# A change to a kernel

A Trainium2 kernel in Tile. Each change is traced through the code before it is run; then its result is given, and at the end why.

## The inputs

From the reference program:

~~~python
D_MODEL = 1024
BATCH = 1
SEQ = 2048
DEPTH = 1
DEC_BATCH = 8
DEC_SEQ = 16
PAST_LEN = 512
CHUNK = 64
Q_BLOCK = 128
EPS = 1e-6
D_SSD = 512
SSD_HEAD_DIM = 64
N_SSD_HEADS = D_SSD // SSD_HEAD_DIM
N_SSD_GROUPS = 2
SSD_HEADS_PER_GROUP = N_SSD_HEADS // N_SSD_GROUPS
D_STATE = 128
SSD_CONV_W = 4
SSD_CONV_DIM = D_SSD + 2 * N_SSD_GROUPS * D_STATE
D_FOX = 512
FOX_HEAD_DIM = 64
N_FOX_HEADS = D_FOX // FOX_HEAD_DIM
FOX_SCALE = FOX_HEAD_DIM ** -0.5
D_MIX = D_SSD + D_FOX
IN_COLS = D_SSD + SSD_CONV_DIM + N_SSD_HEADS + 3 * D_FOX + N_FOX_HEADS
D_FF = 2816
FFN_CONV_W = 3
kernel_name = 'hymba_ssd_fox_convffn_stream_step'
_drawn_inputs = setup_inputs
def setup_inputs(seed: int = 0) -> dict:
    key = jax.random.key(seed)
    ks = jax.random.split(key, 24)
    f32 = jnp.float32
    nrm = lambda k, shape, s=1.0: jax.random.normal(k, shape, f32) * s
    dt0 = jnp.exp(jax.random.uniform(ks[12], (DEPTH, N_SSD_HEADS), f32) * (math.log(0.1) - math.log(0.001)) + math.log(0.001))
    return {
        'x_prompt': nrm(ks[0], (BATCH, SEQ, D_MODEL)),
        'x_sample': nrm(ks[1], (DEC_BATCH, DEC_SEQ, D_MODEL)),
        'cache_fox_k': nrm(ks[2], (DEPTH, DEC_BATCH, PAST_LEN, N_FOX_HEADS, FOX_HEAD_DIM)),
        'cache_fox_v': nrm(ks[3], (DEPTH, DEC_BATCH, PAST_LEN, N_FOX_HEADS, FOX_HEAD_DIM)),
        'cache_fox_logf': jax.nn.log_sigmoid(nrm(ks[4], (DEPTH, DEC_BATCH, PAST_LEN, N_FOX_HEADS)) + 3.0),
        'state_ssd': nrm(ks[5], (DEPTH, DEC_BATCH, N_SSD_HEADS, SSD_HEAD_DIM, D_STATE), 0.5),
        'state_ssd_conv': nrm(ks[6], (DEPTH, DEC_BATCH, SSD_CONV_W - 1, SSD_CONV_DIM)),
        'state_ffn_conv': nrm(ks[7], (DEPTH, DEC_BATCH, FFN_CONV_W - 1, 2 * D_FF)),
        'norm1_g': 1.0 + nrm(ks[8], (DEPTH, D_MODEL), 0.02),
        'w_in': nrm(ks[9], (DEPTH, D_MODEL, IN_COLS), D_MODEL ** -0.5),
        'ssd_conv_w': nrm(ks[10], (DEPTH, SSD_CONV_W, SSD_CONV_DIM), SSD_CONV_W ** -0.5),
        'ssd_conv_b': nrm(ks[11], (DEPTH, SSD_CONV_DIM), 0.02),
        'ssd_dt_bias': dt0 + jnp.log(-jnp.expm1(-dt0)),
        'ssd_a_log': jnp.log(jax.random.uniform(ks[13], (DEPTH, N_SSD_HEADS), f32, 1.0, 16.0)),
        'ssd_d': 1.0 + nrm(ks[14], (DEPTH, N_SSD_HEADS), 0.1),
        'ssd_norm_g': 1.0 + nrm(ks[15], (DEPTH, D_SSD), 0.02),
        'fox_f_bias': jax.random.uniform(ks[16], (DEPTH, N_FOX_HEADS), f32, 1.0, 5.0),
        'w_out': nrm(ks[17], (DEPTH, D_MIX, D_MODEL), D_MIX ** -0.5),
        'norm2_g': 1.0 + nrm(ks[18], (DEPTH, D_MODEL), 0.02),
        'w_up': nrm(ks[19], (DEPTH, D_MODEL, 2 * D_FF), D_MODEL ** -0.5),
        'ffn_conv_w': nrm(ks[20], (DEPTH, FFN_CONV_W, 2 * D_FF), FFN_CONV_W ** -0.5),
        'ffn_conv_b': nrm(ks[21], (DEPTH, 2 * D_FF), 0.02),
        'w_down': nrm(ks[22], (DEPTH, D_FF, D_MODEL), D_FF ** -0.5),
        'final_norm_g': 1.0 + nrm(ks[23], (D_MODEL,), 0.02),
    }
def setup_inputs(seed=0):
    import zlib
    import numpy as np
    out = dict(_drawn_inputs(seed))
    spreads = {}
    factors = {'cache_fox_logf': 8.203,
     'ssd_norm_g': 3.718,
     'norm2_g': 2.874,
     'ffn_conv_b': 4.457,
     'final_norm_g': 8.437}
    for name, (base, spread) in spreads.items():
        noise = np.random.default_rng([zlib.crc32(name.encode()), seed]).standard_normal(out[name].shape)
        drawn = base * np.exp(spread * noise) if base else spread * noise
        out[name] = __import__('jax').numpy.asarray(drawn.astype(out[name].dtype))
    for name, factor in factors.items():
        out[name] = (out[name] * factor).astype(out[name].dtype)
    return out
~~~

## The kernel

This version passes the check below. Parts that the changes do not touch are left out, as marked.

~~~python
from contextlib import ExitStack
import concourse.bass as bass
import concourse.tile as tile
from concourse import mybir
from concourse.masks import make_identity
from concourse._compat import with_exitstack
F32 = mybir.dt.float32
F32R = mybir.dt.float32r
BF16 = mybir.dt.bfloat16
AF = mybir.ActivationFunctionType
ALU = mybir.AluOpType
AX = mybir.AxisListType
PSUM = bass.MemoryType.PSUM
DRAM = bass.MemoryType.DRAM
P = 128
D = 1024
KT = D // P
SEQ = 2048
NB = 8
# ... lines 20 to 22 left out
NTILE = TOK // P
SMP = NTILE - 1
# ... lines 25 to 27 left out
NFF = FF // P
# ... lines 29 to 31 left out
PAD1 = 4
PAD2 = 2
NPART = 4
# ... lines 35 to 40 left out
KB = 4
DQ = "sass"
YB = 9
WB = 6
XB = 1
QB = 4
PB = 5
WA = 3
# ... lines 49 to 54 left out
def hybrid_step(ctx: ExitStack, tc: tile.TileContext, i: dict, o: dict):
    nc = tc.nc
    V, S, G, T = nc.vector, nc.scalar, nc.gpsimd, nc.tensor
    dma, dW, dS, dA = ({"s": nc.sync, "a": nc.scalar, "g": nc.gpsimd}[x].dma_start for x in DQ)
    ctx.enter_context(nc.allow_non_contiguous_dma(reason="small layout moves"))
    dram = ctx.enter_context(tc.tile_pool(name="dram", bufs=1, space=DRAM))
# ... lines 61 to 67 left out
    mix_d = dram.tile([NTILE, P, KT, P], F32, name="mix_d")
# ... lines 69 to 72 left out
    const = ctx.enter_context(tc.tile_pool(name="const", bufs=1))
    ident = const.tile([P, P], F32, name="ident")
# ... lines 75 to 78 left out
    cb = B.enter_context(tc.tile_pool(name="cb", bufs=1, side="right"))
    ones = cb.tile([P, P], F32, name="ones")
    V.memset(ones, 1.0)
    g1c = cb.tile([P, KT], F32, name="g1c")
    nc.scalar.dma_start(g1c, i["g1c"])
    def split(src, hi, lo, heng, leng):
        if heng is S:
            S.copy(hi, src)
        else:
            heng.tensor_copy(hi, src)
        leng.tensor_sub(lo, src, hi.bitcast(F32))
    def split2(src, hi, lo, leng):
        S.copy(hi, src)
        m = src.shape[1] // 2
        for c in (slice(0, m), slice(m, 2 * m)):
            leng.tensor_sub(lo[:, c], src[:, c], hi[:, c].bitcast(F32))
    def rsq(ss, n):
        G.tensor_scalar(ss, ss, 1.0 / n, EPS, op0=ALU.mult, op1=ALU.add)
        G.tensor_tensor(ss, ss, mhalf[:, 0:ss.shape[1]], op=ALU.pow)
# ... lines 98 to 108 left out
    psb = B.enter_context(tc.tile_pool(name="psb", bufs=1, space=PSUM, side="right"))
    ap_ = A.enter_context(tc.tile_pool(name="a", bufs=1, reuse_waits="tile"))
    psa = A.enter_context(tc.tile_pool(name="psa", bufs=1, space=PSUM, reuse_waits="tile"))
    def at(shape, tag, bufs, dt=F32):
        return ap_.tile(shape, dt, tag=tag, name=tag, bufs=bufs)
# ... lines 114 to 117 left out
    def bt_(shape, tag, bufs, dt=F32):
        return bp.tile(shape, dt, tag=tag, name=tag, bufs=bufs)
# ... lines 120 to 125 left out
    def a_head(p):
        first = p == 0
        prev = wins_of[p - 1][-1] if p else None
        wins_of[p] = []
        todo = []
        for e, w in enumerate(part_windows(p)):
            todo.append((e, w, w[0] // P, 2, PAD1, i["xTw"][w[0] // 256]))
            if w[2]:
                todo.append((e, w, SMP, 1, PAD1 + w[1] - w[0], i["xTs"]))
        def load(e, w, c0, n, col, xsrc):
            xTs = []
            for kk in range(0, KT, 4):
                xT = at([P, 4, 256], "qk" if first and e and n == 2 else "xT", 2)
                dma(xT[:, :, :n * P], xsrc[:, kk:kk + 4])
# ... lines 140 to 170 stand in the diff
            N = n * P
            if col == PAD1:
                W = win_width(w, PAD1)
                wt = at([P, 2, KT, W], f"nT{e}", 1, F32R)
                if not e and first:
                    V.memset(wt[:, :, :, 0:PAD1].bitcast(F32), 0.0)
                else:
                    pw, pt = wins_of[p][0] if e else prev
                    ed = PAD1 + pw[1] - pw[0]
                    V.tensor_copy(wt[:, :, :, 0:PAD1], pt[:, :, :, ed - PAD1:ed].bitcast(F32))
                wins_of[p].append((w, wt))
            wt = wins_of[p][e][1]
            pr = tpt()
            for c in range(n):
                T.matmul(pr[:, c * P:(c + 1) * P], ones, dgs[c], start=True, stop=True)
            for kk in range(0, KT, 4):
                xT = xTs[kk // 4]
                for k in range(4):
# ... lines 189 to 209 stand in the diff
        xTs = load(*todo[1])
        dgs = diagonals(ss[2:4])
        yield
        yield from rows(*todo[1], xTs, dgs)
        yield
    def gates(p, dtf):
        n = 5 if p == 0 else 4
        cs = [SMP] if p == 0 else []
        t = at([P, 5, 16], "g_t", 1)
        u = at([P, 5, 16], "g_u", 1)
        s = at([P, 5, 16], "g_s", 1)
        z = at([P, 5, 16], "g_z", 1)
        ac = at([P, 5, 16], "g_a", 1)
        t, u, s, z, ac = (x[:, :n] for x in (t, u, s, z, ac))
        V.tensor_add(t, dtf[:, :n], b16[:, None, :].to_broadcast([P, n, 16]))
# ... lines 225 to 230 stand in the diff
        V.tensor_mul(z, s, s)
# ... lines 232 to 237 stand in the diff
        ld = at([P, 5, 16], "g_ld", 1)[:, :n]
        V.tensor_mul(ld[:, :, 0:8], t[:, :, 0:8], abc[:, None, :].to_broadcast([P, n, 8]))
        V.tensor_scalar_mul(ld[:, :, 8:16], t[:, :, 8:16], -1.0)
        lf = at([P, 5, 8], "g_lf", 1)[:, :n]
        V.tensor_copy(lf, ld[:, :, 8:16])
# ... lines 243 to 248 stand in the diff
        T.matmul(pc[:, 128:192], ones, ld[:, 0:4].rearrange("p c x -> p (c x)"), start=True, stop=True)
        if p == 0:
            T.matmul(pc[:, 64:80], btri, ld[:, 4], start=True, stop=True)
            T.matmul(pc[:, 192:208], blk2, ld[:, 4], start=True, stop=True)
        ct = at([P, 2, 5, 16], "g_ct", 1)[:, :, :n]
        V.tensor_copy(ct, pc[:, 0:256].rearrange("p (a c x) -> p a c x", a=2, x=16)[:, :, :n])
        tp_ = at([P, 5, 8], "g_tp", 1)[:, :n]
        V.tensor_sub(tp_, ct[:, 1, :, 0:8], ct[:, 0, :, 0:8])
        regs = [(slice(0, 4), slice(4 * p, 4 * p + 4))] + ([(slice(4, 5), slice(SMP, SMP + 1))] if p == 0 else [])
        for a, b in regs:
            V.tensor_copy(dt_t[:, b], t[:, a, 0:8])
            V.tensor_copy(acs[:, b], ct[:, 0, a, 0:8])
# ... lines 261 to 266 stand in the diff
        pr = tpt()
        T.transpose(pr[0:8 * n, 0:P], an[:, 0:8 * n], ident)
        ar = at([40, P], "g_ar", 1)
        V.tensor_copy(ar[0:8 * n], pr[0:8 * n, 0:P])
        dS(ac_d[4 * p:4 * p + 4].rearrange("c h p -> (c h) p"), ar[0:32])
        if p == 0:
            dS(ac_d[SMP], ar[32:40])
        nf = at([P, 4, 8], "g_nf", 1)
        for c in range(4):
            V.scalar_tensor_tensor(nf[:, c], ct[:, 0, c, 8:16], -1.0, car, op0=ALU.mult, op1=ALU.subtract)
            V.tensor_add(car, car, ct[:, 1, c, 8:16])
        nh = at([P, 2, 32], "g_nh", 1, F32R)
        split(nf.rearrange("p c h -> p (c h)"), nh[:, 0], nh[:, 1], V, V)
        yield
        for a in range(2):
            pr = tpt()
            for c in range(4):
                T.transpose(pr[0:8, c * P:(c + 1) * P], nh[:, a, c * 8:(c + 1) * 8].bitcast(F32), ident)
# ... lines 285 to 293 left out
        T.matmul(pd[:, 0:64], ones, dm.rearrange("p b h -> p (b h)"), start=True, stop=True)
        S.activation(decs.rearrange("p b h -> p (b h)"), pd[:, 0:64], AF.Exp)
        clf = at([P, 512], "xT", 2)
        dma(clf[:, 0:256], i["clf"])
        pc = tpt()
        T.matmul(pc[:, 0:256], tri, clf[:, 0:256], start=True, stop=True)
        T.matmul(pc[:, 256:512], ones, clf[:, 0:256], start=True, stop=True)
        lcs = pc[:, 0:256].rearrange("p (b c h) -> p b c h", c=4, h=8)
        ltt = pc[:, 256:512].rearrange("p (b c h) -> p b c h", c=4, h=8)
        snf = at([P, 512], "xt", XB)[:, 0:256].rearrange("p (b h c) -> p b h c", h=8, c=4)
# ... lines 304 to 309 left out
        split(snf.rearrange("p b h c -> p (b h c)"), snh[:, 0], snh[:, 1], V, V)
        yield
        pr = tpt()
        for a in range(4):
            T.transpose(pr[:, a * P:(a + 1) * P], snh[:, a // 2, (a % 2) * P:(a % 2 + 1) * P].bitcast(F32), ident)
# ... lines 315 to 321 left out
        V.tensor_reduce(ow, ow8, op=ALU.add, axis=AX.X)
        V.scalar_tensor_tensor(ow, ct[:, 0, 4, 8:16], -1.0, ow, op0=ALU.mult, op1=ALU.subtract)
        owh = at([P, 2, 8], "g_owh", 1, F32R)
        split(ow, owh[:, 0], owh[:, 1], V, V)
        yield
        pr = tpt()
# ... lines 328 to 343 stand in the diff
                    a = PAD1 + (c * P if c != SMP else w[1]) - w[0]
                    for k in range(KT):
                        we = wm[k // 4][:, :, k % 4]
                        T.matmul(ps[:, :n], wt[:, 0, k, a:a + P], we[:, 0, :n], start=k == 0, stop=False)
                        T.matmul(ps[:, :n], wt[:, 0, k, a:a + P], we[:, 1, :n], start=False, stop=False)
                        T.matmul(ps[:, :n], wt[:, 1, k, a:a + P], we[:, 0, :n], start=False, stop=k == KT - 1)
                        if k == KT // 2 - 1:
# ... lines 351 to 356 stand in the diff
                vt = at([P, 256], "ev", 3)
                S.copy(vt, ps[:, 0:256])
                dS(o["v"][c][:, half * 256:(half + 1) * 256], vt)
                if half == 1:
                    V.tensor_copy(dtf[:, 4 if c == SMP else c % 4], ps[:, 256:272])
            return f
        def use_z(half):
            def f(ps, c):
                th = at([P, 256], "ev", 3)
                S.activation(th, ps[:, 0:256], AF.Tanh, scale=0.5)
                zt = at([P, 256], "ev", 3)
# ... lines 368 to 385 stand in the diff
                for k in range(KT):
                    wk = wt[:, :, k, PAD1 - pad:PAD1 - pad + W]
                    T.matmul(ps[:, :W], wc[:, 0, k, :], wk[:, 0], start=k == 0, stop=False)
                    T.matmul(ps[:, :W], wc[:, 0, k, :], wk[:, 1], start=False, stop=False)
                    T.matmul(ps[:, :W], wc[:, 1, k, :], wk[:, 0], start=False, stop=k == KT - 1)
                    if k == KT // 2 - 1:
# ... lines 392 to 397 stand in the diff
            def f(ps, w, W):
                n = w[1] - w[0]
                src = ps[:, 0:n]
                cc = slice(w[0] % 512, w[0] % 512 + n)
                S.activation(sp[:, 0, cc], src, AF.Copy, scale=sc)
                V.scalar_tensor_tensor(sp[:, 1, cc], src, sc, sp[:, 0, cc].bitcast(F32), op0=ALU.mult, op1=ALU.subtract)
                if kind:
                    kf = at([P, 256], "ev", 3)
                    S.copy(kf, src)
                    dS(kT_d[pair, :, w[0]:w[1]], kf)
                if w[2]:
                    st = at([P, 256], "ev", 3)
                    S.activation(st[:, 0:P], ps[:, W - P:W], AF.Copy, scale=sc)
                    dS((o["s_fox_kT"] if kind else qs_d)[pair], st[:, 0:P])
                if w[1] % 512:
                    return
                tt = slice(w[1] - 512, w[1])
                for e in range(2):
                    h = 2 * pair + e
                    hi, lo = (sp[e * 64:(e + 1) * 64, a].bitcast(F32) for a in range(2))
                    dS((k1_d if kind else q1_d)[h, 0, :, tt], hi if kind else lo)
                    dS((k1_d if kind else q1_d)[h, 1, :, tt], lo if kind else hi)
                    dS((k2_d if kind else q2_d)[h, 0:64, tt], hi)
            return f
        def use_x(ct):
            def f(ps, w, W):
                n = w[1] - w[0]
                ac = at([P, 384], "cac", 2)
                th = at([P, 384], "cth", 2)
                off = W - PAD1
                S.activation(ac[:, :off], ps[:, PAD1:W], AF.Identity, scale=cw1[:, ct, 3:4], bias=cw1[:, ct, 4:5])
                for j in range(3):
                    V.scalar_tensor_tensor(ac[:, 0:n], ps[:, 1 + j:1 + j + n], cw1[:, ct, j:j + 1], ac[:, 0:n],
                                           op0=ALU.mult, op1=ALU.add)
                if w[2]:
                    for j in range(3):
                        a = (3 - j) * NB
                        V.scalar_tensor_tensor(ac[:, n + a:off], ps[:, PAD1 + n:W - a], cw1[:, ct, j:j + 1], ac[:, n + a:off],
                                               op0=ALU.mult, op1=ALU.add)
                    V.tensor_add(ac[:, n:n + 24], ac[:, n:n + 24], sc1[:, ct].rearrange("p t b -> p (t b)"))
                S.activation(th[:, :off], ac[:, :off], AF.Tanh)
                V.scalar_tensor_tensor(th[:, :off], th[:, :off], 1.0, ac[:, :off], op0=ALU.add, op1=ALU.mult)
                c0 = w[0] // P
                dS(xb_d[c0:c0 + 2, :, ct, :].rearrange("c p t -> p c t"), th[:, 0:256].rearrange("p (c t) -> p c t", t=P))
                if w[2]:
                    dS(xb_d[SMP, :, ct, :], th[:, 256:384])
                    V.tensor_copy(cs1[:, ct, 3:27], ps[:, W - 24:W])
# ... lines 445 to 459 stand in the diff
    def ssd_chunk(c):
        smp = c == SMP
        xb = bt_([P, 8, P], "xb", 1)
        dma(xb, xb_d[c])
        zt = bt_([P, 512], "zt", 1)
# ... lines 465 to 470 stand in the diff
        pb = pss()
        for g in range(2):
            T.transpose(pb[:, g * P:(g + 1) * P], xb[:, 4 + g], ident)
        for g in range(2):
# ... lines 475 to 478 left out
        S.copy(bt, pb[:, 0:256])
# ... lines 480 to 486 left out
        for k in range(4):
            T.transpose(px[:, k * P:(k + 1) * P], xb[:, k], ident)
# ... lines 489 to 493 left out
        G.tensor_mul(h3(xe), h3(xd), b8(te[:, c]))
        yield
        yield
        py = pss()
        for h in range(8):
            for hf in range(2):
                T.matmul(py[hf * 64:(hf + 1) * 64, h * 64:(h + 1) * 64], sg[:, h, hf * 64:(hf + 1) * 64],
# ... lines 501 to 512 left out
        else:
            for b in range(NB):
                s0 = bt_([P, 512], "k12", KB)
                dma(s0, i["s0T"][b])
# ... lines 517 to 536 left out
        V.scalar_tensor_tensor(yt, yt, 0.5, zt, op0=ALU.mult, op1=ALU.mult)
        yield
        ss = bt_([P, 2], "ss", 2)
# ... lines 540 to 543 left out
        for g in range(2):
            gs = slice(g * 256, (g + 1) * 256)
# ... lines 546 to 554 left out
    def load_k(h, kb):
        k12 = bt_([P, 2, 528], "k12", KB, F32R)
# ... lines 557 to 560 left out
    def load_ks(h, kb):
        ks = bt_([P, 512], "ks", 3, F32R)
# ... lines 563 to 580 left out
    def s_phase(h, qb, done, rest):
# ... lines 582 to 584 left out
        for kb in range(qb + 1):
            ks = load_ks(h, kb)
# ... lines 587 to 614 left out
    late, chores, exps = [], [], []
# ... lines 616 to 620 left out
    def t_phase(h, qb, q12, yl, dn):
# ... lines 622 to 635 left out
        for kb in order:
            kk = load_k(h, kb)
            vr = load_v(h, kb)
            for jj in range(4):
# ... lines 640 to 649 left out
                first = kb == qb and jj == 0
                while len(late) >= (3 if late and late[0][0] == "first" else 2):
                    kind, a, x = late.pop(0)
                    if kind == "first":
                        a.append(psb.tile([P, 512], F32, tag="pv", name="pv", bufs=1))
# ... lines 655 to 657 left out
    def t_rest():
        while late:
            kind, a, x = late.pop(0)
# ... lines 661 to 663 left out
    def attention():
        done, rest = [], []
# ... lines 666 to 673 left out
        for n, (p, h) in enumerate(heads):
# ... lines 675 to 683 left out
            nxt = size[n + 1] if n + 1 < len(heads) else 0
            for _ in t_phase(h, p, done[n], yl, dn):
                k += 1
                if chores:
                    chores.pop(0)()
                while at_s < cum + size[n] + nxt * k // size[n] + LEAD:
                    next(ahead, None)
# ... lines 691 to 693 left out
            while len(done) <= n + 1 < len(heads):
                next(ahead, None)
        t_rest()
    def sample_attention():
        ex = bt_([P, 8, NT], "yt", 1)
        keep = bt_([P, NT], "keep", 1)
        G.affine_select(ex, bh3, pattern=[[-NT, 8], [-1, NT]], compare_op=ALU.is_ge, fill=0.0, base=0, channel_multiplier=1)
# ... lines 701 to 706 left out
        G.affine_select(e3, o3[0:8], pattern=[[-1, 8], [0, NT]], compare_op=ALU.is_equal, fill=0.0, base=0, channel_multiplier=1)
# ... lines 708 to 717 left out
        dma(qTs, qs_d.rearrange("j p t -> p j t"))
        kTs = bt_([P, 4, P], "yt", 1)
        dma(kTs, o["s_fox_kT"].rearrange("j p t -> p j t"))
        qbd = bt_([P, NB, 4, 2 * NT], "q12", QB)
        V.memset(qbd, 0.0)
        for e in range(2):
            rs = slice(e * 64, (e + 1) * 64)
            for j in range(4):
                V.tensor_copy(qbd[rs, :, j, e * NT:(e + 1) * NT], qTs[rs, j].rearrange("p (t b) -> p b t", b=NB))
        for b in range(NB):
            for a in range(2):
                dma(nfb[32 * a:32 * a + 8, 0:PAST].bitcast(F32), sf_d[a, b])
                V.tensor_copy(nfb[32 * a:32 * a + 8, PAST:], nfs[:, a].rearrange("p (t b) -> p b t", b=NB)[:, b])
            kT, vc = [], []
            for a in range(2):
                kt = bt_([P, 2, PAST + NT], "k12", KB)
                dma(kt[:, :, 0:PAST], i["ckT"][b, 2 * a:2 * a + 2].rearrange("j p k -> p j k"))
                V.tensor_copy(kt[:, :, PAST:], kTs.rearrange("p j (t b) -> p j b t", b=NB)[:, 2 * a:2 * a + 2, b])
                kT += [kt[:, 0], kt[:, 1]]
            vn = bt_([NT, 512], "yl", 2)
            dma(vn, o["v"][SMP].rearrange("(t b) d -> b t d", b=NB)[b])
            for a in range(2):
# ... lines 740 to 745 stand in the diff
                for j in range(4):
                    T.matmul(ps[e][32 * j:32 * j + 32, :HW], qbd[:, b, j], kT[j][:, cc], start=True, stop=False,
                             tile_position=(0, 32 * j))
                T.matmul(ps[e][:, :HW], eh, nfb[:, cc], start=False, stop=True)
# ... lines 750 to 756 left out
            for e in range(2):
                S.activation(pr[:, e * HW:(e + 1) * HW], ps[e][:, :HW], AF.Exp, bias=nm[:, 2:3], accum_out=nm[:, 3 + e:4 + e])
# ... lines 759 to 763 left out
            for c in range(4):
                T.transpose(pk[:, c * P:(c + 1) * P], pr[:, c * P:(c + 1) * P], ident)
            pT = bt_([P, 512], "pr", PB)
            S.copy(pT, pk)
            pk = pss()
            T.transpose(pk[0:NT, 0:P], pr[:, PAST:], ident)
# ... lines 770 to 772 left out
            pz = pss()
            for c in range(5):
                for j in range(4):
                    js = slice(j * P, (j + 1) * P)
                    T.matmul(pz[32 * j:32 * j + 32, 0:P], pT[:, c * P + 32 * j:c * P + 32 * j + 32] if c < 4 else pt5[:, 32 * j:32 * j + 32],
                             vc[c][:, js] if c < 4 else vn[:, js], start=c == 0, stop=c == 4, tile_position=(0, 32 * j))
            zs = bt_([P, 64], "zs", 2)
            V.tensor_scalar_mul(zs, pz[:, 0:64], nm[:, 6:7])
            V.scalar_tensor_tensor(zs, pz[:, 64:128], nm[:, 7:8], zs, op0=ALU.mult, op1=ALU.add)
            yield
            pk = pss()
            T.transpose(pk[0:64, 0:P], zs, ident)
            V.tensor_copy(ys.rearrange("p h (t b) -> p h t b", b=NB)[:, :, :, b], pk[0:64, 0:P].rearrange("p (h t) -> p h t", t=NT))
            yield
# ... lines 787 to 793 stand in the diff
            raws[k] = op.tile([P, D], F32, tag="raw", name="raw", bufs=2)
            dma(raws[k], i["w_out"][0, k * P:(k + 1) * P, :])
        load(0)
        load(1)
# ... lines 798 to 815 stand in the diff
        def part(e, k):
            cc = slice(e * 512, (e + 1) * 512)
            T.matmul(ps[e], mx[:, 0, k], wo[k][:, 0, cc], start=k == 0, stop=False)
            T.matmul(ps[e], mx[:, 0, k], wo[k][:, 1, cc], start=False, stop=False)
            T.matmul(ps[e], mx[:, 1, k], wo[k][:, 0, cc], start=False, stop=k == KT - 1)
        with tc.issue_after(after) if after is not None else ExitStack():
            if c >= 12 and c != SMP:
                for k in range(KT):
                    for e in range(2):
                        part(e, k)
            else:
                for e in range(2):
                    for k in range(KT):
# ... lines 829 to 834 stand in the diff
        dS(h_d[c], y)
    ys_ = {}
    nwin = []
    def prep(w, early=False):
        W = win_width(w, PAD2)
        wt = nTp.tile([P, 2, KT, W], F32R, tag="nT", name="nT")
# ... lines 841 to 847 left out
        for c in win_tiles(w):
            col = PAD2 + c * P - w[0] if c != SMP else sb
            nt = tp.tile([P, D], F32, tag="nt", name="nt")
            ss = tp.tile([P, 2], F32, tag="ss", name="ss")
            if early:
                dA(nt, h_d[c])
                for e in range(2):
                    jk = tp.tile([P, 512], F32, tag="ac0", name="ac")
                    S.activation(jk, nt[:, e * 512:(e + 1) * 512], AF.Square, accum_out=ss[:, e:e + 1])
                V.tensor_add(ss[:, 0:1], ss[:, 0:1], ss[:, 1:2])
                src = nt
            else:
                src = yp.tile([P, D], F32, tag="y", name="y")
                dA(src, h_d[c])
                ys_[c] = src
                S.activation(nt, src, AF.Square, accum_out=ss[:, 0:1])
            rsq(ss[:, 0:1], D)
            V.scalar_tensor_tensor(nt, src, ss[:, 0:1], g2B, op0=ALU.mult, op1=ALU.mult)
            for kk in range(2):
                ptt = psm.tile([P, 4, P], F32, tag="mm", name="tp")
                for k in range(4):
                    T.transpose(ptt[:, k, :], nt[:, (4 * kk + k) * P:(4 * kk + k + 1) * P], ident)
                split(ptt, wt[:, 0, 4 * kk:4 * kk + 4, col:col + P], wt[:, 1, 4 * kk:4 * kk + 4, col:col + P], S, V)
        nwin.append((w, wt))
    def load_w(src):
        raw = rp.tile([P, D], F32, tag="raw", name="raw")
        dW(raw, src)
        wr = bp3.tile([P, 2, D], F32R, tag="w", name="wr", bufs=WB)
        split(raw, wr[:, 0], wr[:, 1], S, G)
        return wr
    def up(f, wg, ht, base, w, wt):
# ... lines 879 to 882 left out
        for e in range(2):
            ct = f + e * NFF
            ps = psm.tile([P, 512], F32, tag="mm", name="mm")
            wc = wg[e].rearrange("p a (k c) -> p a k c", c=P)
            mm3(ps, lambda k: wc[:, 0, k, :], lambda k: wc[:, 1, k, :], wt, W, KT)
            ac = tp.tile([P, 512], F32, tag=f"ac{e}", name="ac")
            S.activation(ac[:, :off], ps[:, PAD2:W], AF.Identity, scale=cw2[:, ct, 2:3], bias=cw2[:, ct, 3:4])
            for j in range(2):
                V.scalar_tensor_tensor(ac[:, 0:n], ps[:, j:j + n], cw2[:, ct, j:j + 1], ac[:, 0:n], op0=ALU.mult, op1=ALU.add)
# ... lines 892 to 915 left out
    def finish(c):
        y = ys_.pop(c)
        nt = tp.tile([P, D], F32, tag="nt", name="nt")
        ss = tp.tile([P, 2], F32, tag="ss", name="ss")
        S.activation(nt, y, AF.Square, accum_out=ss[:, 0:1])
# ... lines 921 to 925 left out
    def ffn_part(x):
        part = FPARTS[x]
        tiles = [c for w in part for c in win_tiles(w)]
# ... lines 929 to 969 left out
    G.affine_select(tri, ones, pattern=[[1, P]], compare_op=ALU.is_ge, fill=0.0, base=0, channel_multiplier=-1)
# ... lines 971 to 976 left out
    G.affine_select(btri, blk2, pattern=[[1, P]], compare_op=ALU.is_ge, fill=0.0, base=0, channel_multiplier=-1)
    o3 = ones.rearrange("p (b t) -> p b t", t=NT)
    bh3 = cb.tile([P, 8, NT], F32, name="bh3")
    G.affine_select(bh3, o3, pattern=[[-NT, 8], [0, NT]], compare_op=ALU.is_ge, fill=0.0, base=0, channel_multiplier=1)
    G.affine_select(bh3, bh3, pattern=[[NT, 8], [0, NT]], compare_op=ALU.is_ge, fill=0.0, base=NT - 1, channel_multiplier=-1)
    identb = cb.tile([P, P], BF16, name="identb")
    V.tensor_copy(identb, ident)
    maskT = cb.tile([P, P], BF16, name="maskT")
    V.memset(maskT, 0.0)
    G.affine_select(maskT, maskT, pattern=[[-1, P]], compare_op=ALU.is_ge, fill=NEG, base=0, channel_multiplier=1)
    cw1 = cb.tile([P, 8, 5], F32, name="cw1")
    dma(cw1, i["cw1"])
    V.tensor_scalar_mul(cw1, cw1, 0.5)
    b16 = cb.tile([P, 16], F32, name="b16")
    dma(b16[:, 0:8], i["ssd_dt_bias"][0:1, :].to_broadcast([P, 8]))
    dma(b16[:, 8:16], i["fox_f_bias"][0:1, :].to_broadcast([P, 8]))
    abc = cb.tile([P, 8], F32, name="abc")
    dma(abc, i["ssd_a_log"][0:1, :].to_broadcast([P, 8]))
    S.activation(abc, abc, AF.Exp)
    V.tensor_scalar_mul(abc, abc, -1.0)
    dbc = cb.tile([P, 8], F32, name="dbc")
    dma(dbc, i["ssd_d"][0:1, :].to_broadcast([P, 8]))
    ngB = cb.tile([P, 512], F32, name="ngB")
    dma(ngB, i["ssd_norm_g"][0:1, :].to_broadcast([P, 512]))
# ... lines 1001 to 1013 left out
    s1 = at([P, 512], "xt", XB)[:, 0:192].rearrange("p (k t b) -> p k t b", k=8, b=NB)
    dma(s1, i["st1"])
# ... lines 1016 to 1024 left out
    def constant_rows():
# ... lines 1026 to 1028 left out
        for row, v in ((q2_d[:, 64:66], 0), (q2_d[:, 66:68], 1), (k2_d[:, 66:68], 0)):
            for c in range(4):
                dma(row.rearrange("h r k -> r h k")[:, :, c * 512:(c + 1) * 512], cst[:, v:v + 1].to_broadcast([2, H, 512]))
    def chain(*gs):
        for g in gs:
            yield from g
    def chunks(*cs):
        return chain(*(ssd_chunk(c) for c in cs))
    def part_steps(p):
        body = bodies[p]
        hd = a_head(p + 1) if p + 1 < NPART else None
# ... lines 1040 to 1046 stand in the diff
            return
        next(hd)
        yield ("wait", 1)
        next(hd)
        yield ("wait", 3)
        next(hd)
        yield ("wait", 1)
        next(hd)
        bodies.append(a_body(p + 1))
        for c in bodies[p + 1]:
            if c is None:
                return
            yield c
    def out_steps():
# ... lines 1061 to 1068 stand in the diff
        nonlocal tp, op, pso
        tp = F.enter_context(tc.tile_pool(name="t3", bufs=2, reuse_waits="tile"))
# ... lines 1071 to 1085 stand in the diff
        n = hold = 0
        stage, credit = 0, 0.0
        gen = part_steps(0)
        side, given, total, cnt, side_p = None, 0, 0, 0, -1
        for u in att:
            if u is None:
                credit += 3.0
            else:
                if u != side_p:
                    for _ in side or ():
                        pass
                    side_p = u
                    f, total = sides[u]
# ... lines 1099 to 1101 left out
                while given < total * cnt // (32 * (u + 1)):
                    next(side, None)
                    given += 1
                if hold:
                    hold -= 1
                    continue
                if gen is not None:
                    start = fill[stage - 1][2] if stage else 0
# ... lines 1110 to 1115 stand in the diff
                elif isinstance(c, tuple):
                    hold = c[1]
                else:
                    credit -= c
        for _ in side:
            pass
        if gen is not None:
            for _ in gen:
                pass
    B.close()
    one = F.enter_context(tc.tile_pool(name="o3", bufs=1, side="right", reuse_waits="tile"))
    g2B = one.tile([P, D], F32, name="g2B")
    dA(g2B, i["norm2_g"][0:1, :].to_broadcast([P, D]))
    yp = F.enter_context(tc.tile_pool(name="y3", bufs=YB, side="right", reuse_waits="tile"))
    nTp = F.enter_context(tc.tile_pool(name="nT2", bufs=2, side="right", reuse_waits="tile"))
    psm = F.enter_context(tc.tile_pool(name="psm3", bufs=5, space=PSUM, side="right", reuse_waits="tile"))
    for w, cs in zip(FPARTS[0], ((11, 12, 13), (14, 15))):
        prep(w, True)
        for c in cs:
            for _ in out_proj(c, None if c >= 12 else pv_ins[-1]):
                pass
    gfB = one.tile([P, D], F32, name="gfB")
    dA(gfB, i["final_norm_g"].rearrange("(a d) -> a d", a=1).to_broadcast([P, D]))
    cw2 = one.tile([P, 2 * NFF, 4], F32, name="cw2")
    dA(cw2, i["cw2"])
    s2 = tp.tile([P, 2 * NFF, 2, NB], F32, tag="nt", name="s2")
    dA(s2, i["st2"])
# ... lines 1143 to 1151 left out
    rp = F.enter_context(tc.tile_pool(name="r3", bufs=3, reuse_waits="tile"))
# ... lines 1153 to 1157 left out
def _lay_in(x):
    import numpy as np
    x = {k: np.asarray(v) for k, v in x.items()}
    def tiles_cm(w):
        n = w.shape[1] // P
        return w.reshape(KT, P, n, P).transpose(2, 1, 0, 3)
    def tiles_tm(w):
        return w.reshape(KT, P, w.shape[1]).transpose(1, 0, 2)
    w = x["w_in"][0]
    xs = x["x_sample"].transpose(1, 0, 2).reshape(P, D)
    xp = x["x_prompt"][0]
    a = {
        "xr": np.concatenate([xp, xs]).reshape(NTILE, P, D),
        "xTw": xp.reshape(8, 256, KT, P).transpose(0, 3, 2, 1),
        "xTs": xs.reshape(P, KT, P).transpose(2, 1, 0),
        "w_cm": np.concatenate([tiles_cm(w[:, C_Q:C_K]), tiles_cm(w[:, C_K:C_V]), tiles_cm(w[:, C_X:C_DT])]).reshape(16, P, D),
        "w_tm0": tiles_tm(np.concatenate([w[:, C_V + 256:C_F], w[:, C_DT:C_Q], w[:, C_F:]], axis=1)),
        "w_tm": np.stack([tiles_tm(w[:, c:c + 256]) for c in (C_V, C_Z, C_Z + 256)]),
# ... lines 1176 to 1226 left out
~~~

## The check

Each version is built for the chip and then run in the instruction-level simulator with its race detector on. The run must end, and the outputs must be finite and agree with the reference within bounds. A version can fail by a data race, a semaphore race, a deadlock, NaN or inf, wrong values, a read of memory that it has not written, or a refusal by the build. The simulator fills memory that was never written with NaN and refuses most reads of bytes that still belong to an earlier tile. Tile gives a tile its slot at its first write; tiles of one tag take their slots in the order in which the code first writes them, while other ready work may be reordered; a deadlock over slots is found when the kernel is built. The race detector takes semaphore waits and drains, with what follows from them, as order. Queue order serves between TensorE's matmuls and transposes, except in the row-tile case below; on another engine it does not order a compute instruction's write after an earlier compute instruction's read, whatever the distance. It also counts as data races, when nothing orders them, two engines on one PSUM bank and 32-partition quadrant, reads included; two matmuls from different row tiles of one tiling mode into one bank and quadrant; and two Pool instructions in which different Q7 cores both read or both write the same 16 partitions, the cores being counted from each operand's start partition. A wait on an engine's compute instruction covers its earlier compute instructions. Most reads of SBUF or PSUM bytes last written under another tensor's name are refused, padding included.

## Change 1, to the kernel above

~~~diff
--- before.py
+++ after.py
@@ -140,31 +140,30 @@
                 xTs.append(xT)
             return xTs
         def sizes_by_columns(n, xTs):
-            sq = at([P, 2, 4, 256], "cmw", WA)
+            sq = []
             for kk in range(2):
-                S.activation(sq[:, kk, :, :n * P], xTs[kk][:, :, :n * P], AF.Square)
+                sq.append(bt_([P, 4 * 264], "k12", KB)[:, 0:D].rearrange("p (k t) -> p k t", k=4))
+                S.activation(sq[kk][:, :, :n * P], xTs[kk][:, :, :n * P], AF.Square)
             pz = tpt()
             for c in range(n):
                 for k in range(KT):
-                    T.matmul(pz[:, c:c + 1], sq[:, k // 4, k % 4, c * P:(c + 1) * P], ones[:, 0:1], start=k == 0, stop=k == KT - 1)
+                    T.matmul(pz[:, c:c + 1], sq[k // 4][:, k % 4, c * P:(c + 1) * P], ones[:, 0:1], start=k == 0, stop=k == KT - 1)
             ss = at([P, 2], "ss", 4)
             V.tensor_scalar(ss[:, 0:n], pz[:, 0:n], 1.0 / D, EPS, op0=ALU.mult, op1=ALU.add)
             G.tensor_tensor(ss[:, 0:n], ss[:, 0:n], mhalf[:, 0:n], op=ALU.pow)
             return [ss[:, c:c + 1] for c in range(n)]
-        def sizes(c):
-            ss = at([P, 2], "ss", 4)
-            for hf in range(2):
-                xt = at([P, 512], "xt", XB)
-                dA(xt, i["xr"][c][:, hf * 512:(hf + 1) * 512])
-                S.activation(xt, xt, AF.Square, accum_out=ss[:, hf:hf + 1])
-            V.tensor_add(ss[:, 0:1], ss[:, 0:1], ss[:, 1:2])
-            rsq(ss[:, 0:1], D)
-            return ss[:, 0:1]
+        def half_row(n):
+            xt = at([P, 512], "xt", XB)
+            dma(xt, i["xr"][todo[0][2] + n // 2][:, n % 2 * 512:(n % 2 + 1) * 512])
+            return xt
         def diagonals(ss):
             dgs = []
             for x in ss:
                 dg = at([P, P], "dg", 2)
-                S.activation(dg, ident, AF.Identity, scale=x)
+                if first:
+                    V.tensor_scalar_mul(dg, ident, x)
+                else:
+                    S.activation(dg, ident, AF.Identity, scale=x)
                 dgs.append(dg)
             return dgs
         def rows(e, w, c0, n, col, xsrc, xTs, dgs):
@@ -189,21 +188,41 @@
                     V.scalar_tensor_tensor(xT[:, k, :N], xT[:, k, :N], g1c[:, kk + k:kk + k + 1], pr[:, :N],
                                            op0=ALU.mult, op1=ALU.mult)
                 split(xT[:, :, :N], wt[:, 0, kk:kk + 4, col:col + N], wt[:, 1, kk:kk + 4, col:col + N], S,
-                      V if kk else G)
+                      V if kk or first else G)
                 if not kk:
                     yield
         if first:
             for t in todo:
                 xTs = load(*t)
-                dgs = diagonals(sizes_by_columns(t[3], xTs))
+                if t is todo[0]:
+                    wload()
+                    wload()
+                ss = sizes_by_columns(t[3], xTs)
+                if t is todo[0]:
+                    wsplit()
+                dgs = diagonals(ss)
                 yield
                 for _ in rows(*t, xTs, dgs):
                     pass
+                if t is todo[0]:
+                    wsplit()
                 yield
             return
         xTs = load(*todo[0])
-        ss = [sizes(todo[0][2] + c) for c in range(4)]
-        yield
+        xt = half_row(0)
+        yield
+        ss = []
+        for n in range(8):
+            if n % 2 == 0:
+                x = at([P, 2], "ss", 4)
+            S.activation(xt, xt, AF.Square, accum_out=x[:, n % 2:n % 2 + 1])
+            if n < 7:
+                xt = half_row(n + 1)
+            if n % 2:
+                V.tensor_add(x[:, 0:1], x[:, 0:1], x[:, 1:2])
+                rsq(x[:, 0:1], D)
+                ss.append(x[:, 0:1])
+            yield
         dgs = diagonals(ss[0:2])
         yield
         yield from rows(*todo[0], xTs, dgs)
@@ -225,6 +244,7 @@
         V.tensor_scalar_mul(t[:, :, 8:16], t[:, :, 8:16], -1.0)
         S.activation(u, t, AF.Abs)
         S.activation(u, u, AF.Exp, scale=-1.0)
+        yield
         V.tensor_scalar_add(s, u, 2.0)
         V.reciprocal(s, s)
         V.tensor_mul(s, s, u)
@@ -232,6 +252,7 @@
         V.tensor_scalar_mul(ac, z, 1.0 / 17)
         for m in (15, 13, 11, 9, 7, 5, 3):
             V.scalar_tensor_tensor(ac, ac, 1.0 / m, z, op0=ALU.add, op1=ALU.mult)
+        yield
         V.scalar_tensor_tensor(ac, ac, 1.0, s, op0=ALU.add, op1=ALU.mult)
         V.tensor_scalar_max(t, t, 0.0)
         V.scalar_tensor_tensor(t, ac, 2.0, t, op0=ALU.mult, op1=ALU.add)
@@ -243,6 +264,7 @@
         dS(o["logf"][:, 4 * p:4 * p + 4], lf[:, 0:4])
         if p == 0:
             dS(o["logf"][:, SMP], lf[:, 4])
+        yield
         yield
         pc = tpt()
         T.matmul(pc[:, 0:64], tri, ld[:, 0:4].rearrange("p c x -> p (c x)"), start=True, stop=True)
@@ -261,6 +283,7 @@
             S.activation(te[:, b], tp_[:, a], AF.Exp)
             S.activation(ea[:, b], ct[:, 0, a, 0:8], AF.Exp)
         S.activation(dec[:, 4 * p:4 * p + 4], ct[:, 1, 0:4, 0:8], AF.Exp)
+        yield
         yield
         an = at([P, 40], "g_an", 1)
         V.tensor_copy(an[:, 0:8 * n].rearrange("p (c h) -> p c h", h=8), ct[:, 0, :, 0:8])
@@ -328,16 +351,48 @@
         for a in range(2):
             T.transpose(pr[0:8, a * P:(a + 1) * P], owh[:, a].bitcast(F32), ident)
         V.tensor_copy(nfs, pr[0:8, 0:256].rearrange("p (a t) -> p a t", a=2))
+    def queue_of_weights():
+        q = []
+        for p in range(NPART):
+            for x in ("v1", 0, "v0", 4, 1, 5, 2, 6, 3, 7, 8, "z0", 9, "z1", 10, 11, 12, 13, 14, 15):
+                if isinstance(x, int):
+                    q.append((i["w_cm"][x], None))
+                else:
+                    src, n = {"v1": (i["w_tm0"], 272), "v0": (i["w_tm"][0], 256), "z0": (i["w_tm"][1], 256),
+                              "z1": (i["w_tm"][2], 256)}[x]
+                    q += [(src[:, 4 * e:4 * e + 4], n) for e in range(2)]
+        return q
+    wq, raws, tiles, used = queue_of_weights(), [], [], [0]
+    def wload():
+        src, n = wq[len(raws)]
+        raw = at([P, 4 * 272], "craw", 2)
+        raw = raw[:, 0:D].rearrange("p (k c) -> p k c", c=P) if n is None else raw[:, 0:4 * n].rearrange("p (k c) -> p k c", c=n)
+        dma(raw, src.rearrange("p (k c) -> p k c", c=P) if n is None else src)
+        raws.append(raw)
+    def wsplit():
+        j = len(tiles)
+        n = wq[j][1]
+        if n is None:
+            we = at([P, 2, KT, P], "cmw", WA, F32R)
+        else:
+            we = at([P, 2, 4, n], "cmw", WA, F32R)
+        split2(raws[j], we[:, 0], we[:, 1], G)
+        tiles.append(we)
+    def pump():
+        if len(tiles) < len(raws) and len(tiles) - used[0] < WA:
+            wsplit()
+        while len(raws) < len(wq) and len(raws) - len(tiles) < 2:
+            wload()
+    def need(n):
+        while len(tiles) < used[0] + n:
+            if len(raws) == len(tiles):
+                wload()
+            wsplit()
+        return tiles[used[0]:used[0] + n]
     def a_body(p):
         wins = wins_of[p]
-        def proj_tm(src, n, use):
-            wm = []
-            for e in range(2):
-                raw = at([P, 4, 272], "craw", 2)
-                dW(raw[:, :, :n], src[:, 4 * e:4 * e + 4])
-                we = at([P, 2, 4, 272], "cmw", WA, F32R)
-                split2(raw[:, :, :n], we[:, 0, :, :n], we[:, 1, :, :n], G)
-                wm.append(we)
+        def proj_tm(n, use):
+            wm = need(2)
             for w, wt in wins:
                 for c in win_tiles(w):
                     ps = mmt()
@@ -351,6 +406,7 @@
                             yield 1.45
                     use(ps, c)
                     yield 1.45
+            used[0] += 2
         dtf = at([P, 5, 16], "dtf", 1)
         def use_v(half):
             def f(ps, c):
@@ -368,18 +424,8 @@
                 V.scalar_tensor_tensor(zt, th, 1.0, ps[:, 0:256], op0=ALU.add, op1=ALU.mult)
                 dS(z_d[c][:, half * 256:(half + 1) * 256], zt)
             return f
-        yield from proj_tm(i["w_tm0"], 272, use_v(1))
-        gs = gates(p, dtf)
-        next(gs)
-        yield from proj_tm(i["w_tm"][0], 256, use_v(0))
-        def load_cm(ct):
-            raw = at([P, 4 * 272], "craw", 2)
-            dW(raw[:, 0:D], i["w_cm"][ct])
-            wc = at([P, 2, KT, P], "cmw", WA, F32R)
-            split2(raw[:, 0:D].rearrange("p (k c) -> p k c", c=P), wc[:, 0], wc[:, 1], G)
-            return wc
-        def proj_cm(ct, use, pad):
-            wc = load_cm(ct)
+        def proj_cm(use, pad):
+            wc, = need(1)
             for w, wt in wins:
                 W = win_width(w, PAD1) - PAD1 + pad
                 ps = mmt()
@@ -392,6 +438,7 @@
                         yield W * 0.0055
                 use(ps, w, W)
                 yield W * 0.0055
+            used[0] += 1
         def use_qk(kind, pair):
             sc = 0.125 if kind == 0 else 1.0
             sp = at([P, 2, 512], "qk", 2, F32R)
@@ -445,15 +492,27 @@
                 if w[1] == SEQ:
                     V.tensor_copy(cs1[:, ct, 0:3], ps[:, W - 3:W])
             return f
-        for pair in range(4):
-            for ct, kind in ((pair, 0), (4 + pair, 1)):
-                next(gs, None)
-                yield from proj_cm(ct, use_qk(kind, pair), 0)
+        yield from proj_tm(272, use_v(1))
+        gs = gates(p, dtf)
+        def rest():
+            yield from proj_cm(use_qk(0, 0), 0)
+            yield from proj_tm(256, use_v(0))
+            yield from proj_cm(use_qk(1, 0), 0)
+            for pair in range(1, 4):
+                yield from proj_cm(use_qk(0, pair), 0)
+                yield from proj_cm(use_qk(1, pair), 0)
+        for c in rest():
+            next(gs, None)
+            yield c
+        for _ in gs:
+            pass
         yield None
-        for ct in range(8):
-            yield from proj_cm(8 + ct, use_x(ct), PAD1)
-        yield from proj_tm(i["w_tm"][1], 256, use_z(0))
-        yield from proj_tm(i["w_tm"][2], 256, use_z(1))
+        yield from proj_cm(use_x(0), PAD1)
+        yield from proj_tm(256, use_z(0))
+        yield from proj_cm(use_x(1), PAD1)
+        yield from proj_tm(256, use_z(1))
+        for ct in range(2, 8):
+            yield from proj_cm(use_x(ct), PAD1)
         if p == NPART - 1:
             dS(o["conv1"], cs1)
         yield None
@@ -465,6 +524,8 @@
         dma(zt, z_d[c])
         sg = bt_([P, 8, P], "sg", 1)
         dma(sg.rearrange("p h l -> p (h l)"), ac_d[c:c + 1].rearrange("c h p -> c (h p)").to_broadcast([P, D]))
+        yield
+        yield
         for h in range(8):
             S.activation(sg[:, h], sg[:, h], AF.Relu, scale=-1.0, bias=acs[:, c, h:h + 1])
         S.activation(sg, sg, AF.Exp, scale=-1.0)
@@ -740,6 +801,7 @@
                 vt = bt_([P, 2, 528], "k12", KB)
                 dma(vt[:, :, 0:512], i["cv"][b, a * 256:(a + 1) * 256].rearrange("(c p) d -> p c d", p=P))
                 vc += [vt[:, 0], vt[:, 1]]
+            yield
             ps = [pss(), pss()]
             for e in range(2):
                 cc = slice(e * HW, (e + 1) * HW)
@@ -787,7 +849,7 @@
         for h in range(H):
             dS(mix_d[SMP, (h % 2) * 64:(h % 2 + 1) * 64, 4 + h // 2, :], ys[:, h])
     tp = op = pso = None
-    wo = []
+    wo, ready = [], []
     def out_weights():
         raws = {}
         def load(k):
@@ -798,18 +860,26 @@
         yield ("wait", 3)
         for k in range(KT):
             w = op.tile([P, 2, D], F32R, tag="wo", name="wo", bufs=KT)
-            with tc.issue_after(exps[-1]):
-                split2(raws[k], w[:, 0], w[:, 1], G)
+            split(raws[k], w[:, 0], w[:, 1], G, G)
             wo.append(w)
             if k + 2 < KT:
                 load(k + 2)
             yield ("wait", 2)
-    def out_proj(c, after=None):
+    def out_rows(c):
         mr = op.tile([P, KT, P], F32, tag="raw", name="raw", bufs=2)
+        parts = [slice(0, KT - 1), slice(KT - 1, KT)] if 12 <= c < 16 else [slice(0, KT)]
+        for ks in parts:
+            dA(mr[:, ks], mix_d[c][:, ks])
+        yield
         mx = op.tile([P, 2, KT, P], F32R, tag="mx", name="mx", bufs=2)
-        for ks in ([slice(0, KT - 1), slice(KT - 1, KT)] if 12 <= c < 16 else [slice(0, KT)]):
-            dA(mr[:, ks], mix_d[c][:, ks])
+        for ks in parts:
             split(mr[:, ks], mx[:, 0, ks], mx[:, 1, ks], S, V)
+        yield mx
+    def out_proj(c, after=None, mx=None, nxt=None):
+        if mx is None:
+            g = out_rows(c)
+            next(g)
+            mx = next(g)
         y = op.tile([P, D], F32, tag="y", name="y", bufs=1)
         dA(y, i["xr"][c])
         ps = [pso.tile([P, 512], F32, tag="dn", name="dn") for _ in range(2)]
@@ -829,6 +899,8 @@
                         part(e, k)
                         if k % 2:
                             yield 1.36
+                        if e and k == 4 and nxt is not None:
+                            ready.append(next(nxt))
         for e in range(2):
             cc = slice(e * 512, (e + 1) * 512)
             V.tensor_add(y[:, cc], y[:, cc], ps[e])
@@ -1040,7 +1112,7 @@
         for k, c in enumerate(body):
             if c is None:
                 break
-            if k in (12, 40) and hd:
+            if hd and (k >= 8 and k % 2 == 0 and k <= 24 or k == 40):
                 next(hd)
             yield c
         if not hd:
@@ -1061,8 +1133,17 @@
         A.close()
         open_out()
         yield from out_weights()
-        for c in [SMP] + list(range(11)):
-            yield from out_proj(c)
+        cs = [SMP] + list(range(11))
+        g = out_rows(cs[0])
+        next(g)
+        yield ("wait", 3)
+        mx = next(g)
+        for n, c in enumerate(cs):
+            g = out_rows(cs[n + 1]) if n + 1 < len(cs) else None
+            if g:
+                next(g)
+            yield from out_proj(c, None, mx, g)
+            mx = ready.pop() if g else None
     F = ExitStack()
     O = ExitStack()
     def open_out():
@@ -1071,15 +1152,16 @@
         op = O.enter_context(tc.tile_pool(name="op", bufs=1, reuse_waits="tile"))
         pso = O.enter_context(tc.tile_pool(name="pso", bufs=3, space=PSUM, reuse_waits="tile"))
     fill = [(0, 157.0, 20), (1, 140.0, 80), (2, 140.0, 172), (3, 69.0, 216), (4, 132.0, 318)]
-    sides = {0: (sample_attention, 5 * NB + 1), 1: (lambda: chunks(SMP, 0, 1, 2), 49), 2: (lambda: chunks(3, 4, 5, 6, 7), 51),
-             3: (lambda: chunks(*range(8, 16)), 81)}
-    with tc.manual_schedule(engines={nc.tensor.engine}):
+    sides = {0: (sample_attention, 6 * NB + 1), 1: (lambda: chunks(SMP, 0, 1), 45), 2: (lambda: chunks(2, 3, 4, 5, 6), 61),
+             3: (lambda: chunks(*range(7, 16)), 109)}
+    with tc.manual_schedule(engines={e.engine for e in (T,)}):
         bodies = [a_body(0)]
         for k, c in enumerate(bodies[0]):
             if c is None:
                 break
             if k < 4:
                 next(head0)
+            pump()
             if k == 12:
                 constant_rows()
         att = attention()
@@ -1110,6 +1192,8 @@
                     credit += fill[stage][1] / (fill[stage][2] - start)
             while gen is not None and credit > 0 and not hold:
                 c = next(gen, None)
+                if stage < 4:
+                    pump()
                 if c is None:
                     stage += 1
                     gen = (part_steps(stage) if stage < NPART else out_steps()) if stage < len(fill) else None
~~~

### Trace

1. Diff, hunk by hunk.
- `sizes_by_columns`: squares move from `cmw` to two `k12` tiles in the `bt_` pool. `sizes` becomes `half_row` plus eight steps on `xt` (1 slot). `diagonals` uses V when `first`.
- `rows` and head: G becomes V for `first`; `wload`/`wsplit` are called in head 0; nine yields replace one.
- `gates`: five more yields.
- Weight queue `wq`, `raws` (`craw`, 2 slots), `tiles` (`cmw`, WA=3), `used`; `proj_tm` and `proj_cm` take tiles by `need`.
- `a_body`: new projection order; gates advance on every yield of `rest`.
- `ssd_chunk`: two yields after its DMAs. `sample_attention`: one yield between the `k12` loads and the scores.
- `out_weights`: split on G, no `issue_after`. `out_rows`: row prefetch in `raw`/`mx`.
- `part_steps` indices, `out_steps`, `sides`, `pump` calls.

2. Does the queue order match consumption? The queue per part is v1(2 tiles), 0, v0(2), 4, 1, 5, 2, 6, 3, 7, 8, z0(2), 9, z1(2), 10..15. The body takes v1, q0, v0, k0, then pairs 1 to 3, x0, z0, x1, z1, x2..x7. `use_qk(0, 0)` reads channel tile 0, `use_qk(1, 0)` tile 4, `use_x(0)` tile 8. All match. Shapes: a token-major tile is [P,2,4,n] and `we[:, 0, :n]` reads n columns; a channel tile is [P,2,8,128] and `wc[:, 0, k, :]` fits. `split2` halves 4 or 8 rows. The largest tiles remain 2176 and 1088 floats, so these tags do not grow.

3. Can a `cmw` write need a slot whose readers come later in the fixed TensorE order? `pump` splits only if `len(tiles) - used[0] < WA`, so the new index is at most used+2 and the displaced tile is used-1 or older. `used[0] += 2` or `+= 1` runs after the last matmul of that projection. First trip: head 0 makes tiles 0 and 1; pump adds 2 with used=0. Tile 3 waits for used≥1, which comes as 2 after v1. `need(2)` makes at most used+1. Last: after index 79 of the 80 tiles (20 per part), the `len(raws) < len(wq)` test stops loads.

4. `craw`: a load needs `len(raws) - len(tiles) < 2`, so the tile two back has already been split. In `need` a load occurs only if the counts are equal. Head 0 loads two, then splits one after the squares and one after `rows`. Stage 4, after `A.close()`, never pumps because of `if stage < 4`.

5. Yield count in `a_head(p+1)`: one after `half_row(0)`, eight in the loop, one after `diagonals`, then rows, after the second diagonals, rows, end: 14. `part_steps` calls `next` at k=8,10,..,24 (nine) and 40 (one), then four more: 14. The second half of a body has at least 8·2·2 + 2·4·2 = 48 yields, so k=40 exists. `dgs` therefore exists before `rows`. Head 0 keeps two yields per item, so its callers see no change.

6. Is `xt`, with one slot, safe across yields? Each square is traced before the next `half_row` write. `snf` in `gates(0)` also uses `xt`, but `for _ in gs: pass` ends the gates before the first None, and the head begins in the second half. `xT` has the same answer for `clf`. Four `ss` tiles are live in four slots.

7. Gates now run in the middle of a projection's accumulation. Their matmuls go to `tpt()` tiles and the projection to `mmt()` tiles. Two live PSUM tiles never share a bank, so a `start=True` cannot clear the other group's bits, which the Trainium skill's PSUM page confines to one bank and its quadrants. `pc` is copied to `ct` before the new yield, and the first gate step follows all `dtf` copies.

8. Does the yield in `sample_attention` fill `k12`? It holds kt, kt, vt, vt: four tiles in KB=4 slots, while `t_phase` takes a `k12` tile in `load_k`. If a `load_k` fell between the loads and the score matmuls, its matmuls would precede the scores in TensorE order, yet it would need a slot that only the scores free: a deadlock. So the trips matter.

9. Side 0 has 49 steps over 32 units; step s runs in unit ceil(32s/49). With eight heads and one kb each, `load_k` comes at units 1, 5, .., 29, before that unit's side steps. Loads are step 6b+1, scores 6b+2.
- b=0: units 1 and 2. b=1: 5 and 6. b=2: 9 and 10. b=3: 13 and 14.
- b=4: 17 and 17. b=7: 29 and 29.
No `load_k` lies between. While kk is live, the second vt waits; the scores need only kt, free it, and vt follows. The `pz` step 6b+5 falls in units 4, 8, 12, 16, 19, 23, 27, 31, before the next `load_k`. Lines 1099 to 1101, which set `cnt`, are left out. A count one lower puts loads and scores in units 2,3 / 6,7 / 18,18, and a yield before the loop gives 2,2 / 17,18: neither straddles a `load_k`.

10. Side totals: three chunks of 49-step side 1 leave 18 steps for SMP and 10 per chunk; with two more each, 20+24+1=45, 5·12+1=61, 9·12+1=109. Is each chunk traced after its inputs? Side 1 starts after unit 32, stage 0 ends near 20; side 2 after 96, stage 1 near 80; side 3 after 192, stage 2 near 172. Chunk 12 starts near 192+70=262, stage 3 ends near 216. Chunks only move later.

11. Does `out_rows` read `mix_d` too soon? Stage 4 begins near 216 and spends over 20 units on holds, at about 8 units per row block. Row 7 is fetched near 297; chunk 7 ends near 206. Chunk 10 ends near 249, row 10 is fetched past 320. Attention for rows 0 to 10 belongs to units up to 192.

12. `mx` has two slots: the next one is written at `e and k == 4`, with the current one live and the one before fully read. All of SMP and 0..10 take the `else` branch, so `ready.pop()` always finds one. The last gets `nxt=None`. `raw` holds one prefetched `mr` in two slots.

13. G copies SBUF to SBUF from partition 0 in `split(raws[k], ..., G, G)`; no PSUM operand. The subtraction reads what the same cores wrote, and Tile tracks that dependency. The local `raws = {}` shadows the outer list only inside `out_weights`. The `k12` squares are read only in columns written (`c*P` with c<n).

14. Weighing: the riskiest new access is the four-tile `k12` hold over a yield. `sides = {0: (sample_attention, 6 * NB + 1)` paces it so that no `load_k` intervenes. Nothing printed fails; the pacing lines left out keep some doubt, mainly towards a slot deadlock. A pass is the forecast.

Verdict before the run: it passes the check (chance of passing: 77 in 100).

### Result

The version passed the check. It also gave the right result on a Trainium2 chip.

## Why change 1 passed

A near version deadlocked:

~~~text
DeadlockException: Deadlock detected!
Tile v_2917 (needed by I-2918, InstMemset from kernel.py::628) is waiting for a slot of tag 'v' (without tag= or offset=, a tile's tag is its name) of pool 'b' (bufs=3); all of that tag's slots are held by v_1711, v_2269, v_2756.
Tile cm_5666 (needed by I-5667, InstMemset from kernel.py::578) is waiting for a slot of tag 'cm' (without tag= or offset=, a tile's tag is its name) of pool 'b' (bufs=1); all of that tag's slots are held by cm_5549.
[cut]
~~~

From that version to this one:

~~~diff
--- before.py
+++ after.py
@@ -141,11 +141,12 @@
             return xTs
         def sizes_by_columns(n, xTs):
-            sq = at([P, 2, 4, 256], "cmw", WA)
+            sq = []
             for kk in range(2):
-                S.activation(sq[:, kk, :, :n * P], xTs[kk][:, :, :n * P], AF.Square)
+                sq.append(bt_([P, 4 * 264], "k12", KB)[:, 0:D].rearrange("p (k t) -> p k t", k=4))
+                S.activation(sq[kk][:, :, :n * P], xTs[kk][:, :, :n * P], AF.Square)
             pz = tpt()
             for c in range(n):
                 for k in range(KT):
-                    T.matmul(pz[:, c:c + 1], sq[:, k // 4, k % 4, c * P:(c + 1) * P], ones[:, 0:1], start=k == 0, stop=k == KT - 1)
+                    T.matmul(pz[:, c:c + 1], sq[k // 4][:, k % 4, c * P:(c + 1) * P], ones[:, 0:1], start=k == 0, stop=k == KT - 1)
             ss = at([P, 2], "ss", 4)
             V.tensor_scalar(ss[:, 0:n], pz[:, 0:n], 1.0 / D, EPS, op0=ALU.mult, op1=ALU.add)
~~~

The place most likely to break was the three-slot `cmw` ring. The `manual_schedule` on `T` keeps TensorE in code order, and `pump()` can fill all `WA` slots with weights. Body 0 interleaves with head 0 through `if k < 4: next(head0)`. Head 0 has six yields, so two steps likely ran earlier, in left-out lines.

In the near version the squares also took `cmw`. The first writes then run: squares 0, tiles 0 and 1 (`wsplit()`), squares 1, tile 2 from `pump()`, squares 2 (`SMP`). Tiles 0 to 2 hold all three slots. Tiles 0 and 1 serve v1 matmuls that come after squares 2's `pz` matmuls in TensorE order, so neither can move.

`sq.append(bt_([P, 4 * 264], "k12", KB)...` takes the squares out of that ring. Then `len(tiles) - used[0] < WA` bounds it: a new tile displaces only one whose projection has been traced.

The message prints only tags `v` and `cm` of pool `b`, later tiles, likely stuck behind that TensorE wait; no `cmw` line is printed before the cut. The deciding rule, a fixed order of first writes per tag and a slot deadlock found at build, comes from the stated check.

The trace in hindsight. The forecast was right. Step 3 decided it: new tiles displace only projected ones. It never asked why the squares left `cmw`, nor tested their own `k12` slots, so the risk was only half closed.

Step 3 is false in "80 tiles (20 per part)": each part queues 16 channel tiles plus four pairs, 24, so 96 tiles with last index 95. The bound still holds. Step 1 is false in "five more yields": the diff adds four yields to `gates`, which changes nothing in step 7.

Steps 8 and 9 rested on `cnt` and `load_k` pacing in left-out lines; step 11's "near 297" was an estimate. The result settles the doubt about a slot deadlock under the actual pacing.

To carry over. When weights are prefetched into a ring whose tag also serves scratch tiles, and one engine's order is fixed, list first writes and releases across the interleaved generators: scratch must not wait on prefetched tiles whose readers come later.
